# A change to a kernel

A Trainium2 kernel in Tile. Each change is traced through the code before it is run; then its result is given, and at the end why.

## The inputs

From the reference program:

~~~python
D_MODEL = 1024
BATCH = 1
SEQ = 256
DEPTH = 1
D_MIX = 512
N_BRANCH = 3
GLA_HEADS = 4
GLA_DK = 64
GLA_DV = 128
GLA_RANK = 16
GLA_TAU = 16.0
GLA_CHUNK = 64
POOL_WINDOWS = (2, 4, 8, 16)
POOL_GROUPS = 4
POOL_GC = D_MIX // POOL_GROUPS
MOBA_HEADS = 8
MOBA_DH = D_MIX // MOBA_HEADS
MOBA_BLOCK = 256
MOBA_TOPK = 3
MOBA_QBLOCK = 128
D_FF = -(-8 * D_MODEL // (3 * 256)) * 256
EPS = 1e-6
NEG = -1e30
IN_SIZES = (GLA_HEADS * GLA_DK, GLA_HEADS * GLA_DK, GLA_HEADS * GLA_DV, GLA_RANK,
            GLA_HEADS * GLA_DV, D_MIX, D_MIX, D_MIX, D_MIX, N_BRANCH * D_MODEL)
D_IN = sum(IN_SIZES)
CHUNK = 64
NEG_BIG = -1e30
HG_HEADS = 8
HG_DK = 128
HG_DV = 128
HG_QK = HG_HEADS * HG_DK
HG_W = HG_HEADS * HG_DV
ML_HEADS = 4
ML_DQK = 128
ML_DV = 256
ML_CONV = 4
ML_QK = ML_HEADS * ML_DQK
ML_W = ML_HEADS * ML_DV
MB_HEADS = 16
MB_P = 64
MB_GROUPS = 4
MB_N = 128
MB_CONV = 4
MB_W = MB_HEADS * MB_P
MB_CONV_DIM = MB_W + 2 * MB_GROUPS * MB_N
D_FF_2 = 2816
FFN_CONV = 3
def setup_inputs(seed=0):
    out = dict(first_inputs(seed))
    for name, value in second_inputs(seed + 1).items():
        if name != "x":
            out[name + "_2"] = value
    return out
def setup_inputs(seed=0):
    import zlib
    import numpy as np
    out = dict(_drawn_inputs(seed))
    spreads = {}
    factors = {'hg_norm_g_2': 7.161,
     'ml_conv_b_2': 8.0,
     'ml_norm_g_2': 7.109,
     'mb_conv_b_2': 6.664,
     'mb_d_2': 4.949,
     'mb_norm_g_2': 3.735,
     'ffn_conv_b_2': 6.475,
     'norm2_g_2': 5.228}
    for name, (base, spread) in spreads.items():
        noise = np.random.default_rng([zlib.crc32(name.encode()), seed]).standard_normal(out[name].shape)
        drawn = base * np.exp(spread * noise) if base else spread * noise
        out[name] = jnp.asarray(drawn.astype(out[name].dtype))
    for name, factor in factors.items():
        out[name] = (out[name] * factor).astype(out[name].dtype)
    return out
~~~

## The kernel

This version passes the check below. Parts that the changes do not touch are left out, as marked.

~~~python
from contextlib import ExitStack
import numpy as np
import concourse.bass as bass
import concourse.tile as tile
from concourse import mybir
F32 = mybir.dt.float32
F32R = mybir.dt.float32r
U32 = mybir.dt.uint32
I32 = mybir.dt.int32
AF = mybir.ActivationFunctionType
ALU = mybir.AluOpType
AX = mybir.AxisListType
T = 256
D = 1024
KT = 8
DFF = 2816
FT = DFF // 128
EPS = 1e-6
NEG = -1e30
LV = (1, 2, 4, 8, 16)
KB = {8: 6, 16: 8, 256: 6, 384: 5, 512: 3}
WBUF = dict(wr=2, wh=3, wl=3)
NBIG = 10
PP = 4
MOBA_H = 8
NPOW = 1
SPLIT2 = True
NFIRST = 3
def _const_arrays():
    p = np.arange(128)[:, None]
    parts = {}
    parts["ident"] = np.eye(128)
    parts["ones"] = np.ones((128, 1))
    c = np.arange(384)[None, :]
    t = np.where(c < 128, p, p + 128)
    s = np.where(c < 128, c, c - 128)
    alibi = np.where(s <= t, (s - t).astype(np.float64), NEG).astype(np.float32)
    s = np.where(c < 256, p, p + 128)
    t = np.where(c < 256, c, c - 128)
    parts["cmask"] = np.where(s <= t, 0.0, NEG)
    c = np.arange(32)[None, :]
    s = p % 32
    lv = [(s == c)]
    for L in LV:
        lv.append((s // (2 * L) == c // (2 * L)) & ((s // L) % 2 == 0) & ((c // L) % 2 == 1))
    parts["lvl"] = np.concatenate([m.astype(np.float64) for m in lv], 1)
    sel = np.zeros((128, 20))
    for h in range(4):
        sel[h, h] = sel[32 + h, h] = -1.0
    for h in range(16):
        sel[64 + h, 4 + h] = sel[96 + h, 4 + h] = 1.0
    parts["sel"] = sel
    inv = np.zeros((128, 4, 16))
    for g, w in enumerate((2, 4, 8, 16)):
        inv[:, g, :] = 1.0 / np.minimum(np.arange(16) + 1, w)
    parts["inv"] = inv.reshape(128, 64)
    qs = np.zeros((128, 4))
    for h in range(8):
        qs[64 * (h % 2):64 * (h % 2) + 64, h // 2] = 2.0 ** (h + 1) / 8.0
    parts["qs"] = qs
    off, at = {}, 0
    for k, v in parts.items():
        off[k] = (at, v.shape[1])
        at += v.shape[1]
    return np.ascontiguousarray(np.concatenate(list(parts.values()), 1), dtype=np.float32), off, alibi
CONST, CONST_OFF, ALIBI = _const_arrays()
def _vec_list(i):
    f = np.float32
    def ch(a):
        a = np.asarray(a).reshape(-1)
        return a.reshape(-1, 128).T
    def taps(a):
        a = np.asarray(a)
        a = a.reshape(a.shape[-2], -1, 128)
        return a.transpose(2, 1, 0).reshape(128, -1)
# ... lines 76 to 81 left out
    return [
# ... lines 83 to 89 left out
        ("hg_norm", ch(i["hg_norm_g_2"])),
        ("ml_conv_w", taps(i["ml_conv_w_2"])),
        ("ml_conv_b", ch(i["ml_conv_b_2"])),
        ("ml_norm", ch(i["ml_norm_g_2"])),
        ("mb_conv_w", taps(i["mb_conv_w_2"])),
        ("mb_conv_b", ch(i["mb_conv_b_2"])),
        ("mb_d", np.broadcast_to(np.asarray(i["mb_d_2"]).reshape(1, 16), (128, 16))),
        ("mb_norm", ch(i["mb_norm_g_2"])),
# ... lines 98 to 102 left out
VEC_W = dict(norm_mix_pre=8, norm_ffn_pre=8, gla_b_g=2, gla_norm=1,
             pool_scale=4, norm1=8, hg_lb=8, hg_norm=1, ml_conv_w=32, ml_conv_b=8, ml_norm=2,
             mb_conv_w=64, mb_conv_b=16, mb_d=16, mb_norm=8, norm2=8, ffn_conv_w=132, ffn_conv_b=44,
             rows=2)
VEC_OFF = {}
_at = 0
for _k, _v in VEC_W.items():
    VEC_OFF[_k] = (_at, _v)
    _at += _v
VEC_N = _at
IN1 = dict(gq=0, gk=256, gv=512, gg=1024, gr=1040, pu=1552, mq=2064, mk=2576, mv=3088, gt=3600)
IN2 = dict(hq=0, hf=1024, hi=2048, hg=3072, qk=4096, mv=5120, mif=6144, mo=6152, z=7176, xbc=8200,
           dt=10248, gt=10264)
DOWN = ((0, 8), (8, 8), (16, 6))
PIECES = []
PIECE_AT = {}
def _add(key, mat, k0, nk, c0, nc):
    PIECE_AT[key] = len(PIECES)
    PIECES.append((mat, k0, nk, c0, nc))
def _plan():
    def p(blk, name, js):
        for j in js:
            _add((blk + name, j), "w_in" if blk == "1" else "w_in_2", 0, 8, (IN1 if blk == "1" else IN2)[name] + 256 * j, 256)
    def tail(blk, wo, fg, fu, up0, wd):
        for j in range(4):
            _add((blk + "wo", j), wo, 0, 8, 256 * j, 256)
        for j in range(11):
            _add((blk + "fg", j), fg, 0, 8, 256 * j, 256)
            _add((blk + "fu", j), fu, 0, 8, up0 + 256 * j, 256)
        for j in range(4):
            for s, (k0, nk) in enumerate(DOWN):
                _add((blk + "wd", j, s), wd, k0, nk, 256 * j, 256)
    for n in ("mv", "gv", "mq", "mk"):
        p("1", n, range(2))
    _add(("small", 0), "small0", 0, 8, 0, 128)
    p("1", "gq", range(1))
    p("1", "gk", range(1))
    p("1", "gr", range(2))
    p("1", "pu", range(2))
    for b, m, n in (("c", "w_branch_c", 2), ("b", "w_branch_b", 1), ("a", "w_branch_a", 0)):
        p("1", "gt", range(4 * n, 4 * n + 4))
        for j in range(2):
            _add(("1br" + b, j), m, 0, 4, 512 * j, 512)
    tail("1", "w_out", "ffn_w_gate", "ffn_w_up", 0, "ffn_w_down")
    for n in ("hi", "hf", "hq", "hg"):
        p("2", n, range(4))
    _add(("small", 1), "small1", 0, 8, 0, 128)
    for n, k in (("mv", 4), ("mo", 4), ("qk", 4), ("xbc", 8), ("z", 4)):
        p("2", n, range(k))
    for n, (b, m) in enumerate((("h", "w_br_hg_2"), ("m", "w_br_ml_2"), ("s", "w_br_mb_2"))):
        p("2", "gt", range(4 * n, 4 * n + 4))
        for j in range(4):
            _add(("2br" + b, j), m, 0, 8, 256 * j, 256)
    tail("2", "w_out_2", "w_up_2", "w_up_2", DFF, "w_down_2")
_plan()
BIG = {PIECE_AT[k] for b in "12" for k in ((b + "wo", 3), (b + "fg", 0), (b + "fu", 0))} | {PIECE_AT["2hi", 0]}
def pack(inputs):
    i = {k: np.asarray(v) for k, v in inputs.items()}
    small = np.zeros((2, 1024, 128), np.float32)
    m1, m2 = (i[k].reshape(D, -1) for k in ("w_in", "w_in_2"))
    small[0, :, 0:16] = m1[:, IN1["gg"]:IN1["gg"] + 16]
    small[1, :, 0:4] = m2[:, IN2["mif"]:IN2["mif"] + 4]
    small[1, :, 32:36] = m2[:, IN2["mif"] + 4:IN2["mif"] + 8]
    small[1, :, 64:80] = m2[:, IN2["dt"]:IN2["dt"] + 16]
    i["small0"], i["small1"] = small
    w = np.zeros((len(PIECES), 128, 2048), np.float32)
    for n, (mat, k0, nk, c0, nc) in enumerate(PIECES):
        m = i[mat]
        m = m.reshape(m.shape[-2], m.shape[-1])
        blk = m[k0 * 128:(k0 + nk) * 128, c0:c0 + nc].reshape(nk, 128, nc)
        w[n, :, :nk * nc].reshape(128, nk, nc)[:] = blk.transpose(1, 0, 2)
    vec = np.concatenate([np.asarray(v, np.float32) for _, v in _vec_list(i)], 1)
    return {
        "x": np.ascontiguousarray(i["x"].reshape(T, D)),
        "gains": np.concatenate([i[k].reshape(1, D) for k in ("norm_mix_post", "norm_ffn_post", "final_g_2")], 0),
        "xt": np.ascontiguousarray(i["x"].reshape(T, KT, 128).transpose(2, 1, 0)),
        "w": w,
        "vec": np.ascontiguousarray(vec),
        "wg2": np.ascontiguousarray(i["gla_w_g2"].reshape(16, 256)),
        "wpool": np.ascontiguousarray(i["pool_w"].reshape(4, 128, 128).transpose(1, 0, 2)),
        "const": CONST,
        "alibi": ALIBI,
    }
class Prog:
    def __init__(self, ctx, tc, A):
        self.tc, self.nc, self.A = tc, tc.nc, A
        e = ctx.enter_context
        self.cp = e(tc.tile_pool(name="cp", bufs=1))
        self.wp = e(tc.tile_pool(name="wp", bufs=3))
        self.big = e(tc.tile_pool(name="big", bufs=NBIG))
        self.wk = e(tc.tile_pool(name="wk", bufs=2))
        self.pp = e(tc.tile_pool(name="pp", bufs=PP, space=bass.MemoryType.PSUM))
        self.mx = e(tc.tile_pool(name="mx", bufs=8 - PP, space=bass.MemoryType.PSUM))
# ... lines 196 to 200 left out
    def name(self, s="t"):
        self.n += 1
        return f"{s}{self.n}"
    def b8(self, dt=F32, w=2048):
        return self.big.tile([128, 2056], dt, tag="b8", name=self.name("b"))[:, :w]
    def w1(self, w=256):
        return self.wk.tile([128, w], F32, tag=f"k{w}", name=self.name("k"), bufs=KB[w])
    def hold(self):
        return self.wk.tile([128, 512], F32, tag="hold", name=self.name("hold"), bufs=2)
    def ps(self):
        return self.mx.tile([128, 512], F32, tag="mx", name=self.name("m"))
    def pps(self):
        return self.pp.tile([128, 2, T], F32, tag="pp", name=self.name("pp"))
    def v(self, name, j=0, n=1):
        o, w = VEC_OFF[name]
        return self.vec[:, o + j:o + j + n]
    def c(self, name):
        o, w = CONST_OFF[name]
        return self.const[:, o:o + w]
    def act(self, out, in_, func=AF.Copy, **k):
        return self.nc.scalar.activation(out=out, in_=in_, func=func, **k)
    def tt(self, out, a, b, op):
        return self.nc.vector.tensor_tensor(out=out, in0=a, in1=b, op=op)
    def stt(self, out, a, s, b, op0, op1):
        return self.nc.vector.scalar_tensor_tensor(out=out, in0=a, scalar=s, in1=b, op0=op0, op1=op1)
    def ts(self, out, a, s1, s2, op0, op1=None):
        if op1 is None:
            return self.nc.vector.tensor_scalar(out, a, s1, None, op0=op0)
        return self.nc.vector.tensor_scalar(out, a, s1, s2, op0=op0, op1=op1)
    def mm(self, out, lhsT, rhs, start=True, stop=True):
        return self.nc.tensor.matmul(out, lhsT=lhsT, rhs=rhs, start=start, stop=stop)
    def split(self, src, hi, lo, scale=None):
        self.act(hi, src, AF.Copy, scale=1.0 if scale is None else scale)
        if scale is None:
            self.tt(lo, src, hi.bitcast(F32), ALU.subtract)
        else:
            self.stt(lo, src, scale, hi.bitcast(F32), ALU.mult, ALU.subtract)
    def tick(self):
        for f in self.pend:
            f()
        self.pend = []
        for g in list(self.bg):
            if next(g, self) is self:
                self.bg.remove(g)
    def drain(self, gens=None):
        for g in list(self.bg) if gens is None else gens:
            for _ in g:
                pass
            if g in self.bg:
                self.bg.remove(g)
    def start(self, *gens):
        def run():
            for g in gens:
                yield from g
        g = run()
        self.bg.append(g)
        return g
    def setup(self):
        nc, A = self.nc, self.A
        self.x = self.cp.tile([128, 2, D], F32, name="x")
        self.const = self.cp.tile([128, CONST.shape[1]], F32, name="const")
        self.vec = self.cp.tile([128, VEC_N], F32, name="vecs")
        self.wg2 = self.cp.tile([16, 256], F32, name="wg2")
        self.selr = self.cp.tile([128, 20], F32R, name="selr")
        self.mhalf = self.cp.tile([128, 16], F32, name="mhalf")
        self.nc.gpsimd.memset(self.mhalf, -0.5)
        self.sg = self.cp.tile([128, 16], F32, name="sgain")
        self.ident = self.c("ident")
    def load_first(self):
        nc, A = self.nc, self.A
        xt = self.b8().rearrange("p (k t) -> p k t", k=KT)
        nc.sync.dma_start(out=self.vec, in_=A["vec"])
        for q in range(2):
            nc.sync.dma_start(out=xt[:, 4 * q:4 * q + 4], in_=A["xt"][:, 4 * q:4 * q + 4])
        self.fetch(1)
        for t in range(2):
            nc.sync.dma_start(out=self.x[:, t], in_=A["x"][128 * t:128 * t + 128])
        xg = self.r8()
        for k in range(KT):
            self.ts(xg[0][:, k], xt[:, k], self.v("norm_mix_pre", k), None, ALU.mult)
            self.stt(xg[1][:, k], xt[:, k], self.v("norm_mix_pre", k), xg[0][:, k].bitcast(F32), ALU.mult,
                     ALU.subtract)
        return xg
    def load_consts(self):
        nc, A = self.nc, self.A
        nc.sync.dma_start(out=self.const, in_=A["const"])
        nc.sync.dma_start(out=self.wg2, in_=A["wg2"])
        self.act(self.selr, self.c("sel"))
        self.ts(self.sg[:, 0:1], self.v("gla_norm"), 0.5, None, ALU.mult)
        self.ts(self.sg[:, 1:2], self.v("hg_norm"), 0.5, None, ALU.mult)
        self.ts(self.sg[:, 2:4], self.v("ml_norm", 0, 2), 0.5, None, ALU.mult)
        self.ts(self.sg[:, 4:12], self.v("mb_norm", 0, 8), 0.25, None, ALU.mult)
    def load_gain(self, j):
        g = self.b8(w=D)
        self.nc.gpsimd.dma_start(out=g, in_=self.A["gains"][j:j + 1, :].to_broadcast([128, D]))
        return g
    def fetch(self, upto):
        while self.fetched < min(upto, len(PIECES)):
            n = self.fetched
            mat, k0, nk, c0, ncol = PIECES[n]
            w = nk * ncol
            raw = self.wp.tile([128, 2048], F32, tag="wr", name=f"wr{n}", bufs=WBUF["wr"])
            if n in BIG:
                hi, lo = self.b8(F32R), self.b8(F32R)
            else:
                hi = self.wp.tile([128, 2048], F32R, tag="wh", name=f"wh{n}", bufs=WBUF["wh"])
                lo = self.wp.tile([128, 2048], F32R, tag="wl", name=f"wl{n}", bufs=WBUF["wl"])
            half = [(0, w // 2), (w // 2, w)]
            for a, b in half if n == 0 else [(0, w)]:
                self.nc.sync.dma_start(out=raw[:, a:b], in_=self.A["w"][n, :, a:b])
            for a, b in half if n == 0 or SPLIT2 else [(0, w)]:
                self.split(raw[:, a:b], hi[:, a:b], lo[:, a:b])
            self.split_w[n] = tuple(t[:, :w].rearrange("p (k c) -> p k c", k=nk) for t in (hi, lo))
            self.fetched += 1
    def piece(self, key, ahead=2):
        n = PIECE_AT[key]
        self.fetch(n + 1 + ahead)
        return self.split_w.pop(n)
    def three(self, out, pairs, start=True, stop=True, low=0):
        n = len(pairs)
        k = 0
        for i in (0, 1, 2) if low == 0 else (0, 2, 1):
            for (ah, al), (bh, bl) in pairs:
                a, b = ((ah, bh), (ah, bl), (al, bh))[i]
                self.mm(out, a, b, start=start and k == 0, stop=stop and k == 3 * n - 1)
                k += 1
    def mm_tm(self, out, X, t, w, k0=0, start=True, stop=True):
        s = slice(128 * t, 128 * t + 128)
        self.three(out, [((X[0][:, k0 + k, s], X[1][:, k0 + k, s]), (w[0][:, k], w[1][:, k]))
                         for k in range(w[0].shape[1])], start, stop, 1)
    def proj_cm(self, key, X, done):
        wh, wl = self.piece(key)
        nk, ncol = wh.shape[1], wh.shape[2]
        xh, xl = X
        for c0 in range(0, ncol // 128, 2):
            ps = self.pps()
            for c in range(2):
                s = slice(128 * (c0 + c), 128 * (c0 + c + 1))
                self.three(ps[:, c], [((wh[:, k, s], wl[:, k, s]), (xh[:, k], xl[:, k])) for k in range(nk)])
            done(ps, c0)
        self.tick()
    def proj_tm(self, key, X, done):
        w = self.piece(key)
        ps = self.pps()
        for t in range(2):
            self.mm_tm(ps[:, t], X, t, w)
        done(ps)
        self.tick()
    def small_rows(self, j, X):
        h, l = self.piece(("small", j))
        ps = self.ps()
        self.three(ps[:, :T], [((h[:, k], l[:, k]), (X[0][:, k], X[1][:, k])) for k in range(KT)])
        return ps[:, :T]
    def rsq(self, src, mul, total=False):
# ... lines 355 to 372 left out
    def square_sum(self, src, out):
        w = src.shape[1]
        junk = self.w1(512)
        self.nc.scalar.activation(out=junk[:, :w], in_=src, func=AF.Square, accum_out=out)
    def to_km(self, src, gain, t, hi, lo, scale=None):
        n = src.shape[1] // 128
        one = gain.shape[1] == 1
        s = slice(128 * t, 128 * t + 128)
        parts = []
        for q in range(0, n, 4):
            part = src[:, 128 * q:128 * q + 512]
            if scale is not None:
                hn = self.w1(512)
                if q:
                    self.act(hn, part, scale=scale)
                else:
                    self.ts(hn, part, scale, None, ALU.mult)
                part = hn
            parts.append(part)
        def stage():
            banks = []
            for part in parts:
                ps = self.ps().rearrange("p (k t) -> p k t", k=4)
                for k in range(4):
                    self.nc.tensor.transpose(ps[:, k], part[:, 128 * k:128 * k + 128], self.ident)
                banks.append(ps)
            for b, ps in enumerate(banks):
                q = 4 * b
                if one:
                    self.split(ps, hi[:, q:q + 4, s], lo[:, q:q + 4, s], scale=gain)
                else:
                    for k in range(4):
                        self.split(ps[:, k], hi[:, q + k, s], lo[:, q + k, s], scale=gain[:, q + k:q + k + 1])
        return stage
    def x_rstd(self, t):
        ss = self.w1(8)
        for q in range(2):
            self.square_sum(self.x[:, t, 512 * q:512 * q + 512], ss[:, q:q + 1])
        return self.rsq(ss[:, 0:2], 1.0 / D, total=True)
    def make_h(self, t, gain, h, r=None):
        if r is None:
            r = self.x_rstd(t)
        return self.to_km(self.x[:, t], self.v(gain, 0, KT), t, h[0], h[1], scale=r)
    def post_add(self, t, y, ss, gain):
        r = self.rsq(ss, 1.0 / D, total=True)
        for q in range(2):
            d = self.w1(512)
            xs = self.x[:, t, 512 * q:512 * q + 512]
            self.stt(d, y[q], r, gain[:, 512 * q:512 * q + 512], ALU.mult, ALU.mult)
            self.tt(xs, xs, d, ALU.add)
    def new_h(self):
        def one(nm):
            t = self.wk.tile([128, 2048], F32R, tag=nm, name=self.name(nm), bufs=1)
            return t.rearrange("p (k t) -> p k t", k=KT)
        return one("hhi"), one("hlo")
    def new_at(self, n):
        at = []
        for _ in range(n):
            a = self.b8()[:, :1536].rearrange("p (h c) -> p h c", h=4)
            self.nc.gpsimd.memset(a, 0.0)
            at.append(a)
        return at
    def r8(self, n=8):
        if n == 4:
            a = self.b8(F32R).rearrange("p (s k t) -> p s k t", s=2, k=4)
            return a[:, 0], a[:, 1]
        return tuple(self.b8(F32R).rearrange("p (k t) -> p k t", k=n) for _ in range(2))
    def decay_levels(self, order, where, per, Q, K, Fd, at, tots):
        nc = self.nc
# ... lines 442 to 445 left out
        def banks(n, width, body):
            for s0 in range(0, nh, n):
                pv = self.ps()[:, :2 * n * width].rearrange("p (g c) -> p g c", c=width)
                for i in range(n):
                    body(pv, i, *where(order[s0 + i]))
                yield s0, pv
        def small(q):
            def body(pv, i, p, c):
                for t in range(2):
                    for j in range(4):
                        s = slice(128 * t + 32 * j, 128 * t + 32 * j + 32)
                        self.mm(pv[32 * j:32 * j + 32, 2 * i + t], K[p, c, s], q[p, c, s])
            return banks(per, 32, body)
# ... lines 459 to 465 left out
        for i, L in enumerate((1, 2, 4, 8, 16, 32, 64, 128)):
            if L <= 16:
                for s0, pv in small(Q):
                    nc.vector.copy_predicated(av[:, 2 * s0:2 * s0 + 2 * per], lm(i + 1, 2 * per).bitcast(U32), pv)
            elif L == 32:
                if not at:
                    at.extend(self.new_at(nh // 4))
                def body(pv, i, p, c):
                    for t in range(2):
                        for b in range(2):
                            s = 128 * t + 64 * b
                            self.mm(pv[64 * b:64 * b + 32, 2 * i + t], K[p, c, s:s + 32], Q[p, c, s + 32:s + 64])
                for s0, pv in banks(big, 32, body):
                    for b in range(2):
                        self.place(at, s0, 64 * b, 32, 64 * b + 32, pv[64 * b:64 * b + 32])
            elif L == 64:
                def body(pv, i, p, c):
                    for t in range(2):
                        s = 128 * t
                        self.mm(pv[0:64, 2 * i + t], K[p, c, s:s + 64], Q[p, c, s + 64:s + 128])
                for s0, pv in banks(big, 64, body):
                    self.place(at, s0, 0, 64, 64, pv[0:64])
            else:
                wide = lambda pv: pv.rearrange("p (g two) c -> p g (two c)", two=2)
                def body(pv, i, p, c):
                    self.mm(wide(pv)[:, i], K[p, c, 0:128], Q[p, c, 128:256])
# ... lines 492 to 508 left out
        yield
    def place(self, at, s0, p0, np_, c0, src):
        k, n = src.shape[1] // 2, src.shape[2]
        d = at[s0 // 4][p0:p0 + np_, s0 % 4:s0 % 4 + k].rearrange("p h (b c) -> p h b c", b=3)
        self.act(d[:, :, 0:3:2, c0:c0 + n], src.rearrange("p (h b) c -> p h b c", b=2))
    def decay_out(self, order, V, at, gain, SG, Y):
        nh = len(order)
        for t in range(2):
            ss = self.w1(8)
            bank = [self.ps().rearrange("p (h c) -> p h c", c=128) for _ in range(nh // 4)]
            for i, h in enumerate(order):
                a = at[i // 4][:, i % 4]
                o = bank[h // 4][:, h % 4]
                if t == 0:
                    self.mm(o, a[:, 0:128], V[:, 0, h])
                else:
                    self.mm(o, a[:, 128:256], V[:, 0, h], stop=False)
                    self.mm(o, a[:, 256:384], V[:, 1, h], start=False)
# ... lines 527 to 535 left out
        for t in range(2):
# ... lines 537 to 539 left out
            self.to_km(SG[:, t], gain, t, *Y)()
    def silu2(self, out, src):
        w = 1
        for n in src.shape[1:]:
            w *= n
        th = self.w1(w)
        t3 = th if len(src.shape) == 2 else th.rearrange("p (a b) -> p a b", a=src.shape[1])
        self.act(t3, src, AF.Tanh, scale=0.5)
        self.stt(out, t3, 1.0, src, ALU.add, ALU.mult)
    def moba(self, q, k, v, alibi, OH, OL):
# ... lines 550 to 552 left out
        def scores(h):
# ... lines 554 to 563 left out
            for t in range(2):
                nc.scalar.activation(out=s[:, two[t]], in_=s[:, two[t]], func=AF.Exp, bias=m[:, 2 + t:3 + t],
                                     scale=slope, accum_out=m[:, 4 + t:5 + t])
            nc.vector.reciprocal(out=m[:, 6:8], in_=m[:, 4:6])
            for t in range(2):
                self.ts(s[:, two[t]], s[:, two[t]], m[:, 6 + t:7 + t], None, ALU.mult)
            prob[h] = s
        def turn(h):
            s = prob.pop(h)
            tp = self.ps()
            for j in range(3):
                nc.tensor.transpose(tp[:, 128 * j:128 * j + 128], s[:, 128 * j:128 * j + 128], self.ident)
            turned[h] = self.w1(384)
            self.act(turned[h], tp[:, :384])
        def values(h):
            c, p = h // 2, slice(64 * (h % 2), 64 * (h % 2) + 64)
            pt = turned.pop(h)
            if h % 2 == 0:
                po[c] = self.ps()
            self.mm(po[c][p, 0:256], v[:, 0, 64 * h:64 * h + 64], pt[:, 0:256], stop=False)
            self.mm(po[c][p, 128:256], v[:, 1, 64 * h:64 * h + 64], pt[:, 256:384], start=False)
            if h % 2:
                self.split(po.pop(c)[:, :T], OH[:, c], OL[:, c])
        for i in range(MOBA_H + 2):
            for f, h in ((values, i - 2), (turn, i - 1), (scores, i)):
# ... lines 589 to 591 left out
    def pool_mix(self, u, OH, OL):
        nc = self.nc
        wp = self.hold().rearrange("p (g c) -> p g c", g=4)
        nc.gpsimd.dma_start(out=wp, in_=self.A["wpool"])
        a = self.b8().rearrange("p (s k t) -> p s k t", s=2, k=4)
        src, lag = u, 1
        inv = self.c("inv").rearrange("p (g t) -> p g t", g=4)
        for g, w in enumerate((2, 4, 8, 16)):
            dst = a[:, g % 2]
            self.tt(dst[:, g:, lag:], src[:, g:, lag:], src[:, g:, :T - lag], ALU.add)
            self.act(dst[:, g:, :lag], src[:, g:, :lag])
            p = self.w1()
            self.stt(p, dst[:, g], 1.0 / w, u[:, g], ALU.mult, ALU.subtract)
            self.tt(p[:, :w], dst[:, g, :w], inv[:, g, :w], ALU.mult)
            self.tt(p[:, :w], p[:, :w], u[:, g, :w], ALU.subtract)
            yield
            ps = self.ps()
            self.mm(ps[:, :T], wp[:, g], p)
            self.split(ps[:, :T], OH[:, g], OL[:, g], scale=self.v("pool_scale", g))
            src, lag = dst, 2 * lag
    def gla_decay(self, g1ps, Fd):
# ... lines 613 to 615 left out
        ps = self.ps()
# ... lines 617 to 627 left out
    def gates(self, b, gkey, h):
        G = self.b8().rearrange("p (k t) -> p k t", k=8)
        for j in range(4):
            self.proj_cm((gkey, 4 * b + j), h,
                         lambda ps, c0, j=j: self.act(G[:, 2 * j:2 * j + 2], ps, AF.Tanh, scale=0.5))
        return G
    def branch(self, G, nm, Y, mixed=None):
# ... lines 635 to 637 left out
        per = 4 if Y[0].shape[1] == 4 else 2
        def done(ps, c0, j):
            n = per * j + c0
            acc = self.mix[:, n:n + 2]
            if first:
                self.stt(acc, G[:, n:n + 2], 1.0, ps, ALU.add, ALU.mult)
            else:
                t3 = self.w1(512).rearrange("p (a b) -> p a b", a=2)
                self.stt(t3, G[:, n:n + 2], 1.0, ps, ALU.add, ALU.mult)
                self.tt(acc, acc, t3, ALU.add)
            if mixed:
                self.split(acc, mixed[0][:, n:n + 2], mixed[1][:, n:n + 2], scale=0.5)
# ... lines 650 to 653 left out
        def go(j, t):
            if j not in w:
                w[j] = self.piece((key, j), ahead=2 if j == 0 else 0)
            if (t, j // 2) not in y:
                y[t, j // 2] = self.pps().rearrange("p c t -> p (c t)")
            self.mm_tm(y[t, j // 2][:, 256 * (j % 2):256 * (j % 2) + 256], M, t, w[j])
# ... lines 660 to 703 left out
    def turn(self, store, k, t, ps):
        s = self.w1()
        self.act(s, ps)
        def stage():
            if t == 0:
                store[k] = self.ps().rearrange("p (c t) -> p c t", c=2)
            for c in range(2):
                self.nc.tensor.transpose(store[k][:, c, 128 * t:128 * t + 128], s[:, 128 * c:128 * c + 128],
                                         self.ident)
        return stage
    def ffn(self, blk, h, gate, up, rest):
# ... lines 715 to 717 left out
        def pair(j):
            t = self.w1(512)
            self.tt(t.rearrange("p (a b) -> p a b", a=2), got.pop(("fg", j)), got.pop(("fu", j)), ALU.mult)
            if len(f) % 8 == 0:
                self.fcur = (self.b8(F32R), self.b8(F32R))
            o = 256 * (len(f) % 8)
            hi, lo = self.fcur[0][:, o:o + 512], self.fcur[1][:, o:o + 512]
            self.split(t, hi, lo)
            for c in range(2):
                f.append((hi[:, 256 * c:256 * c + 256], lo[:, 256 * c:256 * c + 256]))
        def late():
            for n, k in enumerate(keys):
                kind, j = k[0][1:], k[1]
                got[kind, j] = (gate, up)[n % 2](st[k], j)
                if n % 2:
                    pair(j)
        self.pend.append(late)
        for j in range(1, 11):
            for kind, ev in (("fg", gate), ("fu", up)):
                if (blk + kind, j) in keys:
                    continue
                def done(ps, c0):
                    self.tick()
                    got[kind, j] = ev(ps, j)
# ... lines 742 to 745 left out
    def block1(self, xg):
        four = lambda t: t.rearrange("p (s k t) -> p s k t", s=2, k=4)
        qk = four(self.b8())
        vv = self.b8().rearrange("p (s t c) -> p s t c", s=2, t=2)
        mq, mk, mv, gv = qk[:, 0], qk[:, 1], vv[:, 0], vv[:, 1]
        r = []
        for t in range(2):
            ss = self.w1(8)
            rt = self.cp.tile([128, 1], F32, name=f"r0_{t}")
# ... lines 755 to 757 left out
            r.append(rt)
        def ev_v(dst, j):
            def done(ps):
                for t in range(2):
                    self.act(dst[:, t, 256 * j:256 * j + 256], ps[:, t], scale=r[t])
            return done
        h = self.new_h()
        for j in range(2):
            self.proj_tm(("1mv", j), xg, ev_v(mv, j))
            self.pend.append(self.make_h(j, "norm_mix_pre", h, r[j]))
        for j in range(2):
            self.proj_tm(("1gv", j), xg, ev_v(gv, j))
        o = CONST_OFF["qs"][0]
        def ev_mq(ps, j):
            for c in range(2):
                self.act(mq[:, 2 * j + c], ps[:, c], scale=self.const[:, o + 2 * j + c:o + 2 * j + c + 1])
        for j in range(2):
            self.proj_cm(("1mq", j), h, lambda ps, c0, j=j: ev_mq(ps, j))
        for j in range(2):
            self.proj_cm(("1mk", j), h, lambda ps, c0, j=j: self.act(mk[:, 2 * j:2 * j + 2], ps))
        yc, ya, yb = self.r8(n=4), [], []
        misc = self.b8()
        at = [misc[:, :1536].rearrange("p (h c) -> p h c", h=4)]
        self.nc.gpsimd.memset(misc[:, :1536], 0.0)
        self.nc.gpsimd.dma_start(out=misc[:, 1536:1920], in_=self.A["alibi"])
        moba = self.start(self.moba(mq, mk, mv, misc[:, 1536:1920], *yc))
        g1 = self.small_rows(0, h)
        gl = self.b8().rearrange("p (s c t) -> p s c t", s=4, c=2)
        Fd, GQ, GK = gl[:, 0], gl[:, 1], gl[:, 2]
        gd = self.start(self.gla_decay(g1, Fd))
        self.proj_cm(("1gq", 0), h, lambda ps, c0: self.act(GQ, ps, scale=0.125))
        self.proj_cm(("1gk", 0), h, lambda ps, c0: self.act(GK, ps))
        self.drain([gd])
        wh = lambda hh: (slice(64 * (hh % 2), 64 * (hh % 2) + 64), hh // 2)
        order = (0, 2, 1, 3)
        ga = self.b8()
        gr, pu = ga[:, :1024].rearrange("p (t c) -> p t c", t=2), ga[:, 1024:].rearrange("p (k t) -> p k t", k=4)
        gla = self.start(
            self.decay_levels(order, wh, 2, GQ, GK, Fd, at, gl[:, 3].rearrange("p c t -> p (c t)")),
            self.decay_out(order, gv.rearrange("p t (h c) -> p t h c", c=128), at, self.sg[:, 0:1], gr, ya))
        for j in range(2):
            self.proj_tm(("1gr", j), h, lambda ps, j=j: self.silu2(gr[:, :, 256 * j:256 * j + 256], ps))
        for j in range(2):
            self.proj_cm(("1pu", j), h, lambda ps, c0, j=j: self.act(pu[:, 2 * j:2 * j + 2], ps))
        self.mix = None
        G = self.gates(2, "1gt", h)
        self.drain([moba])
        yb = self.r8(n=4)
        pool = self.start(self.pool_mix(pu, *yb))
        self.branch(G, "1brc", yc)
        G = self.gates(1, "1gt", h)
        self.drain([pool])
        self.branch(G, "1brb", yb)
        G = self.gates(0, "1gt", h)
        self.drain()
        mixed = self.r8()
        self.branch(G, "1bra", ya, mixed)
        g = self.load_gain(0)
        h = self.new_h()
        def chain(t, y):
            ss = self.w1(8)
            for q in range(2):
                self.square_sum(y[q], ss[:, q:q + 1])
            self.post_add(t, y, ss[:, 0:2], g)
            return self.make_h(t, "norm_ffn_pre", h)
        def gate(ps, j):
            s3 = self.w1(512).rearrange("p (a b) -> p a b", a=2)
            self.act(s3, ps, AF.Silu)
            return s3
# ... lines 827 to 829 left out
        h = self.new_h()
        y = self.b8().rearrange("p (t c) -> p t c", t=2)
        ss = [self.w1(8) for _ in range(2)]
        def part(t, j, ps):
            self.act(y[:, t, 256 * j:256 * j + 256], ps)
            self.square_sum(ps, ss[t][:, j:j + 1])
        def chain(t):
            self.post_add(t, [y[:, t, 0:512], y[:, t, 512:1024]], ss[t][:, 0:4], g)
            return self.make_h(t, "norm1", h)
        return h, self.down_tiles("1wd", f, part, chain)
    def conv(self, out, ps, wname, bname, ch, taps):
        w = lambda k: self.v(wname, taps * ch + k)
        self.act(out, ps, AF.Identity, scale=w(taps - 1), bias=self.v(bname, ch))
        for d in range(1, taps):
            self.stt(out[:, d:], ps[:, :T - d], w(taps - 1 - d), out[:, d:], ALU.mult, ALU.add)
    def conv_silu(self, out, ps, wname, bname, ch0, taps):
        u3 = self.w1(512).rearrange("p (a b) -> p a b", a=2)
        for c in range(2):
            self.conv(u3[:, c], ps[:, c], wname, bname, ch0 + c, taps)
        self.silu2(out, u3)
    def lb_consts(self):
        lbt = self.wk.tile([128, 6, 8], F32, tag="lb", name="lbt", bufs=1)
        l = self.v("hg_lb", 0, 8)
        self.tt(lbt[:, 0], l, l, ALU.subtract)
        self.act(lbt[:, 0], lbt[:, 0], AF.Exp)
        self.nc.vector.reciprocal(out=lbt[:, 1], in_=lbt[:, 0])
        self.tt(lbt[:, 1], lbt[:, 0], lbt[:, 1], ALU.mult)
        self.tt(lbt[:, 0], lbt[:, 1], lbt[:, 1], ALU.subtract)
        self.ts(lbt[:, 1], lbt[:, 0], -0.5, 0.5, ALU.mult, ALU.add)
        self.tt(lbt[:, 2], lbt[:, 1], lbt[:, 0], ALU.add)
# ... lines 860 to 862 left out
    def rows(self, ps):
        nc = self.nc
        x = self.w1()
        na = self.w1()
        self.act(x, ps, AF.Identity, bias=self.v("rows", 0))
        self.stt(na, x, -1.0, x, ALU.mult, ALU.min)
        self.act(na, na, AF.Exp)
        self.act(na, na, AF.Ln, bias=1.0)
        R = self.wk.tile([128, T], F32, tag="rowR", name="rowR", bufs=1)
        nc.vector.memset(R, 0.0)
        one = self.wk.tile([16, T], F32, tag="row1", name="row1", bufs=1)
        nc.vector.memset(one, 1.0)
        rt = lambda n: self.wk.tile([n, T], F32, tag="rowt", name=self.name("rowt"), bufs=3)
        lf, Fc, g = rt(4), rt(4), rt(4)
        self.stt(lf, x[32:36], 0.0, na[32:36], ALU.min, ALU.subtract)
        nc.vector.tensor_tensor_scan(Fc, one[0:4], lf, 0.0, ALU.mult, ALU.add)
        self.tt(R[0:4], x[0:4], Fc, ALU.subtract)
        nc.vector.tensor_tensor_scan(g, R[0:4], R[0:4], 0.0, ALU.max, ALU.max)
        self.tt(R[32:36], Fc, g, ALU.add)
        B = self.wk.tile([128, T], F32R, tag="rowB", name="rowB", bufs=1)
        self.ts(B, R, 0.0, None, ALU.mult)
        self.split(g, B[0:4], B[32:36])
        yield
        dt, da, cum = rt(16), rt(16), rt(16)
        self.stt(dt, x[64:80], 0.0, na[64:80], ALU.max, ALU.add)
        al = self.wk.tile([16, 2], F32, tag="rowa", name="rowa", bufs=1)
        o = VEC_OFF["rows"][0]
        self.act(al[:, 0:1], self.vec[64:80, o + 1:o + 2], AF.Exp)
        self.ts(al[:, 1:2], al[:, 0:1], -1.0, None, ALU.mult)
        self.ts(da, dt, al[:, 1:2], None, ALU.mult)
        nc.vector.tensor_tensor_scan(cum, one, da, 0.0, ALU.mult, ALU.add)
        self.act(R[64:80], cum)
        self.act(R[96:112], dt)
        self.split(cum, B[64:80], B[96:112])
        yield
        ct = self.ps()
        cols = self.wk.tile([128, 2, 128], F32, tag="rowc", name="rowc", bufs=1)
        for i in range(2):
            nc.tensor.transpose(ct[:, 128 * i:128 * i + 128], R[:, 128 * i:128 * i + 128], self.ident)
        self.act(cols, ct[:, :256].rearrange("p (a b) -> p a b", a=2))
        self.ts(cols[:, :, 64:80], cols[:, :, 64:80], -1.0, None, ALU.mult)
        em = self.wk.tile([128, 8], F32, tag="rowe", name="rowe", bufs=1)
        self.act(em.rearrange("p (t h) -> p t h", t=2), cols[:, :, 32:36], AF.Exp, scale=-1.0)
        self.rB, self.rcols, self.em = B, cols, em
        yield
    def row_bc(self, j):
        ps = self.ps()
        self.mm(ps[:, :T], self.selr[:, j:j + 1].to_broadcast([128, 128]), self.rB)
        return ps
    def causal_w(self, j, col):
        msk = self.c("cmask")
        bc = self.row_bc(j)
        w = self.w1(384)
        for i, (a, b, c) in enumerate(((0, 256, 0), (256, 384, 128))):
            self.stt(w[:, a:b], bc[:, c:256], self.rcols[:, i, col:col + 1], msk[:, a:b], ALU.add, ALU.min)
        self.act(w, w, AF.Exp)
        return w
    def mlstm(self, q, k, v, SO, Y):
        nc = self.nc
        dn = self.wk.tile([128, 5, 8], F32, tag="mdn", name="mdn", bufs=1)
        prob = {}
        def scores(h):
            w = self.causal_w(h, h)
            st = self.ps()
            self.mm(st[:, 0:256], k[:, h, 0:128], q[:, h, 0:256])
            self.mm(st[:, 256:384], k[:, h, 128:256], q[:, h, 128:256])
            self.stt(w, st[:, :384], 0.25 * 128 ** -0.5, w, ALU.mult, ALU.mult)
            prob[h] = w
        def values(h):
            s = prob.pop(h)
            for t in range(2):
                nm = self.ps()
                if t == 0:
                    self.mm(nm[:, 0:257], s[:, 0:128], v[:, 0, h])
                else:
                    self.mm(nm[:, 0:257], s[:, 128:256], v[:, 0, h], stop=False)
                    self.mm(nm[:, 0:257], s[:, 256:384], v[:, 1, h], start=False)
                i = 4 * t + h
                self.square_sum(nm[:, 0:256], dn[:, 1, i:i + 1])
                self.ts(dn[:, 0, i:i + 1], nm[:, 256:257], 1.0, None, ALU.mult)
                o = SO[:, t, 256 * h:256 * h + 256]
                self.stt(o, o, 1.0, nm[:, 0:256], ALU.add, ALU.mult)
        for i in range(5):
            if i:
                values(i - 1)
            if i < 4:
                scores(i)
            yield
        self.stt(dn[:, 2], dn[:, 0], -1.0, dn[:, 0], ALU.mult, ALU.max)
        self.tt(dn[:, 2], dn[:, 2], self.em, ALU.max)
        nc.vector.reciprocal(out=dn[:, 3], in_=dn[:, 2])
        self.tt(dn[:, 4], dn[:, 1], dn[:, 3], ALU.mult)
        self.tt(dn[:, 4], dn[:, 4], dn[:, 3], ALU.mult)
        r = self.rsq(dn[:, 4], 1.0 / 256)
        self.tt(dn[:, 3], r, dn[:, 3], ALU.mult)
        yield
        for t in range(2):
            for h in range(4):
                o = SO[:, t, 256 * h:256 * h + 256]
                self.act(o, o, scale=dn[:, 3, 4 * t + h:4 * t + h + 1])
        yield
        Y.extend(self.r8())
        for t in range(2):
            self.to_km(SO[:, t], self.ml_gain, t, *Y)()
            yield
    def ssd(self, xs, Bm, Cm, SZ, Y):
        nc = self.nc
        xd = self.b8().rearrange("p (t h c) -> p t h c", t=2, h=16)
        yd = self.b8().rearrange("p (t h c) -> p t h c", t=2, h=16)
        for t in range(2):
            for q in range(2):
                tp = self.ps()
                for c in range(4):
                    nc.tensor.transpose(tp[:, 128 * c:128 * c + 128], xs[:, 4 * q + c, 128 * t:128 * t + 128], self.ident)
                tv = tp.rearrange("p (h c) -> p h c", h=8)
                hs = slice(8 * q, 8 * q + 8)
                dt = self.rcols[:, t, 96 + 8 * q:104 + 8 * q]
                self.tt(xd[:, t, hs], tv, dt[:, :, None].to_broadcast([128, 8, 64]), ALU.mult)
                d = self.v("mb_d", 8 * q, 8)
                self.tt(yd[:, t, hs], tv, d[:, :, None].to_broadcast([128, 8, 64]), ALU.mult)
                yield
        ss = self.wk.tile([128, 8], F32, tag="sss", name="sss", bufs=1)
        cb, ms, py = {}, {}, {}
        def weights(h):
            g = h // 4
            if h % 4 == 0:
                cb[g] = self.ps()
                self.mm(cb[g][:, 0:256], Bm[:, g, 0:128], Cm[:, g, 0:256])
                self.mm(cb[g][:, 256:384], Bm[:, g, 128:256], Cm[:, g, 128:256])
            w = self.causal_w(4 + h, 64 + h)
            self.stt(w, w, 0.25, cb[g][:, :384], ALU.mult, ALU.mult)
            ms[h] = w
        def values(h):
            g = h // 4
            if h % 4 == 0:
                py[g] = self.ps().rearrange("p (t c) -> p t c", t=2)
            m, c = ms.pop(h), slice(64 * (h % 4), 64 * (h % 4) + 64)
            self.mm(py[g][:, 0, c], m[:, 0:128], xd[:, 0, h])
            self.mm(py[g][:, 1, c], m[:, 128:256], xd[:, 0, h], stop=False)
            self.mm(py[g][:, 1, c], m[:, 256:384], xd[:, 1, h], start=False)
            if h % 4 == 3:
                d = self.w1(512).rearrange("p (t c) -> p t c", t=2)
                self.tt(d, py[g], yd[:, :, 4 * g:4 * g + 4].rearrange("p t h c -> p t (h c)"), ALU.add)
                z = SZ[:, :, 256 * g:256 * g + 256]
                self.tt(z, z, d, ALU.mult)
                for t in range(2):
                    self.square_sum(SZ[:, t, 256 * g:256 * g + 256], ss[:, 4 * t + g:4 * t + g + 1])
        for i in range(0, 18, 2):
            for h in (i - 2, i - 1):
                if h >= 0:
                    values(h)
            for h in (i, i + 1):
                if h < 16:
                    weights(h)
            yield
        r = self.rsq(ss, 1.0 / (256 * 16))
        for t in range(2):
            for g in range(4):
                z = SZ[:, t, 256 * g:256 * g + 256]
                self.act(z, z, scale=r[:, 4 * t + g:4 * t + g + 1])
        yield
        Y.extend(self.r8())
        for t in range(2):
            self.to_km(SZ[:, t], self.sg[:, 4:12], t, *Y)()
            yield
    def block2(self, h, rest):
        eight = lambda t: t.rearrange("p (k t) -> p k t", k=8)
        tm = lambda t: t.rearrange("p (t c) -> p t c", t=2)
        self.lb_consts()
        self.ml_gain = self.cp.tile([128, 8], F32, name="mlg")
        self.ts(self.ml_gain.rearrange("p (h e) -> p h e", e=2), self.v("ml_norm", 0, 2)[:, None, :].to_broadcast([128, 4, 2]),
                0.5, None, ALU.mult)
        V = tm(self.b8())
        keys = [("2hi", j) for j in range(3)]
        self.first_tm(keys, h, lambda k, t, ps: self.act(V[:, t, 256 * k[1]:256 * k[1] + 256], ps) and None, rest)
        self.proj_tm(("2hi", 3), h, lambda ps: self.act(V[:, :, 768:1024], ps))
        Fd, K, Q = eight(self.b8()), eight(self.b8()), eight(self.b8())
        def ev_f(ps, c0, j):
            th = self.w1(512)
            self.act(th.rearrange("p (a b) -> p a b", a=2), ps, AF.Tanh, scale=0.5)
            for c in range(2):
                n = 2 * j + c
                lb = lambda i: self.lb[:, i, n:n + 1]
                a = th[:, T * c:T * c + T]
                self.ts(Fd[:, n], a, lb(1), lb(2), ALU.mult, ALU.add)
                self.ts(K[:, n], a, lb(4), lb(3), ALU.mult, ALU.add)
        for j in range(4):
            self.proj_cm(("2hf", j), h, lambda ps, c0, j=j: ev_f(ps, c0, j))
        for j in range(4):
            self.proj_cm(("2hq", j), h, lambda ps, c0, j=j: self.silu2(Q[:, 2 * j:2 * j + 2], ps))
        SG = tm(self.b8())
        at, yh, ym, ys = [], [], [], []
        hgrn = self.start(
            self.decay_levels(range(8), lambda hh: (slice(0, 128), hh), 8, Q, K, Fd, at, self.b8()),
            self.decay_out(range(8), V.rearrange("p t (h c) -> p t h c", c=128), at, self.sg[:, 1:2], SG, yh))
        for j in range(4):
            self.proj_tm(("2hg", j), h, lambda ps, j=j: self.silu2(SG[:, :, 256 * j:256 * j + 256], ps))
        self.start(self.rows(self.small_rows(1, h)))
        MV = self.b8(w=2056).rearrange("p (t h c) -> p t h c", t=2, h=4)
        self.nc.gpsimd.memset(MV[:, :, :, 256:257], 1.0)
        for j in range(4):
            self.proj_tm(("2mv", j), h, lambda ps, j=j: self.act(MV[:, :, j, 0:256], ps))
        SO = tm(self.b8())
        for j in range(4):
            self.proj_tm(("2mo", j), h, lambda ps, j=j: self.act(SO[:, :, 256 * j:256 * j + 256], ps, AF.Tanh, scale=0.5))
        qk = eight(self.b8())
        for j in range(4):
            self.proj_cm(("2qk", j), h, lambda ps, c0, j=j: self.conv_silu(
                qk[:, 2 * j:2 * j + 2], ps, "ml_conv_w", "ml_conv_b", 2 * j, 4))
        self.drain([hgrn])
        mlstm = self.start(self.mlstm(qk[:, 0:4], qk[:, 4:8], MV, SO, ym))
        xs, bcm = eight(self.b8()), eight(self.b8())
        for j in range(8):
            dst = xs if j < 4 else bcm
            self.proj_cm(("2xbc", j), h, lambda ps, c0, j=j, dst=dst: self.conv_silu(
                dst[:, 2 * (j % 4):2 * (j % 4) + 2], ps, "mb_conv_w", "mb_conv_b", 2 * j, 4))
        SZ = tm(self.b8())
        for j in range(4):
            self.proj_tm(("2z", j), h, lambda ps, j=j: self.silu2(SZ[:, :, 256 * j:256 * j + 256], ps))
        self.drain([mlstm])
        ssd = self.start(self.ssd(xs, bcm[:, 0:4], bcm[:, 4:8], SZ, ys))
        self.mix = None
        G = self.gates(0, "2gt", h)
        self.branch(G, "2brh", yh)
        G = self.gates(1, "2gt", h)
        self.branch(G, "2brm", ym)
        G = self.gates(2, "2gt", h)
        self.drain()
        mixed = self.r8()
        self.branch(G, "2brs", ys, mixed)
        h = self.new_h()
        def chain(t, y):
            for q in range(2):
                xs = self.x[:, t, 512 * q:512 * q + 512]
                self.tt(xs, xs, y[q], ALU.add)
            return self.make_h(t, "norm2", h)
        rest = self.out_tiles("2wo", mixed, chain, None)
        def ev(ps, n0):
            s3 = self.w1(512).rearrange("p (a b) -> p a b", a=2)
            for c in range(2):
                self.conv(s3[:, c], ps[:, c], "ffn_conv_w", "ffn_conv_b", n0 + c, 3)
            return s3
        def gate(ps, j):
            s3 = ev(ps, 2 * j)
            self.act(s3, s3, AF.Silu)
            return s3
        f = self.ffn("2", h, gate, lambda ps, j: ev(ps, FT + 2 * j), rest)
        return f
    def final(self, f, out):
        g = self.load_gain(2)
        def part(t, j, ps):
            xs = self.x[:, t, 256 * j:256 * j + 256]
            self.tt(xs, xs, ps, ALU.add)
        def chain(t):
            r = self.x_rstd(t)
            for q in range(2):
                s = slice(512 * q, 512 * q + 512)
                y = self.w1(512)
                self.stt(y, self.x[:, t, s], r, g[:, s], ALU.mult, ALU.mult)
                (self.nc.scalar if q else self.nc.sync).dma_start(out=out[128 * t:128 * t + 128, s], in_=y)
            return lambda: None
        self.down_tiles("2wd", f, part, chain)()
    def run(self, out):
        self.setup()
        xg = self.load_first()
        self.load_consts()
        h, rest = self.block1(xg)
        f = self.block2(h, rest)
        self.final(f, out)
def kernel(**inputs):
    import concourse.bacc as bacc
    from concourse.bass_utils import run_bass_kernel_spmd
    arrays = pack(inputs)
    nc = bacc.Bacc("TRN2", target_bir_lowering=False, num_devices=1)
    aps = {k: nc.dram_tensor(k, a.shape, mybir.dt.from_np(a.dtype), kind="ExternalInput").ap()
           for k, a in arrays.items()}
    out = nc.dram_tensor("out", (T, D), F32, kind="ExternalOutput").ap()
    with tile.TileContext(nc) as tc, ExitStack() as ctx:
        Prog(ctx, tc, aps).run(out)
    r = run_bass_kernel_spmd(nc, [arrays], core_ids=[0])
    return r.results[0]["out"].reshape(1, T, D)
~~~

## The check

Each version is built for the chip and then run in the instruction-level simulator with its race detector on. The run must end, and the outputs must be finite and agree with the reference within bounds. A version can fail by a data race, a semaphore race, a deadlock, NaN or inf, wrong values, a read of memory that it has not written, or a refusal by the build. The simulator fills memory that was never written with NaN and refuses most reads of bytes that still belong to an earlier tile. Tile gives a tile its slot at its first write; tiles of one tag take their slots in the order in which the code first writes them, while other ready work may be reordered; a deadlock over slots is found when the kernel is built. The race detector takes semaphore waits and drains, with what follows from them, as order. Queue order serves between TensorE's matmuls and transposes, except in the row-tile case below; on another engine it does not order a compute instruction's write after an earlier compute instruction's read, whatever the distance. It also counts as data races, when nothing orders them, two engines on one PSUM bank and 32-partition quadrant, reads included; two matmuls from different row tiles of one tiling mode into one bank and quadrant; and two Pool instructions in which different Q7 cores both read or both write the same 16 partitions, the cores being counted from each operand's start partition. A wait on an engine's compute instruction covers its earlier compute instructions. Most reads of SBUF or PSUM bytes last written under another tensor's name are refused, padding included.

## Change 1, to the kernel above

~~~diff
--- before.py
+++ after.py
@@ -18,7 +18,7 @@
 EPS = 1e-6
 NEG = -1e30
 LV = (1, 2, 4, 8, 16)
-KB = {8: 6, 16: 8, 256: 6, 384: 5, 512: 3}
+KB = {8: 6, 16: 8, 256: 8, 384: 5, 512: 2}
 WBUF = dict(wr=2, wh=3, wl=3)
 NBIG = 10
 PP = 4
~~~

### Trace

1. The diff has one hunk, the dictionary `KB`. The 256 entry goes from 6 to 8 and the 512 entry from 3 to 2. `w1` reads it in `self.wk.tile([128, w], F32, tag=f"k{w}", ..., bufs=KB[w])`, so the slot counts of SBUF tags `k256` and `k512` change. No PSUM bank, semaphore, shape or index changes.

2. Space. A `k256` slot is 256 * 4 = 1024 bytes per partition, so two more cost 2048. A `k512` slot is 512 * 4 = 2048 bytes, and one is removed. The net is 0 bytes, so the SBUF total stays as in the passing code.

3. `k256` with 8 slots. Users are `pool_mix` (`p = self.w1()`), `turn` (`s = self.w1()`) and `rows` (`x`, `na`). Each tile is written before it is read under its own name: `self.act(s, ps)` precedes the transposes, for example. More slots only loosen the waits. This part closes.

4. `k512` with 2 slots: which places hold more than one tile at a time?
 - `square_sum`: `junk` only, free after its activation.
 - `branch`: `t3` only, written by `stt` and read by `tt`.
 - `post_add`: `d` only, per trip of `q`.
 - `ssd`: `d` is last read by `self.tt(z, z, d, ALU.mult)`, then `junk` follows. One at a time.
 - `conv_silu`: `u3` is live, and `silu2` computes w = 2 * 256 = 512 and takes `th`. That makes two, and the output is a `b8` view. It fits exactly.
 - `to_km` with a scale and n = 8: `hn` for q = 0 and q = 4, both held in `parts` until `stage` transposes them. That makes two, with no third in the function.

5. Can the two held `hn` tiles block something before their stage? In block 1, `self.pend.append(self.make_h(j, "norm_mix_pre", h, r[j]))` is followed by `proj_tm`, whose `done` is `ev_v`. It writes `mv` or `gv` and takes no `k512`, and then `tick` runs the stage. That case closes. The `out_tiles`, `down_tiles` and `first_tm` cases turn on left-out lines and are not judged.

6. Block 1's FFN. `gate` takes `s3` (one `k512`), and `pair` takes `t` (a second). The `up` function passed there is left out, so the count is at least two and remains open.

7. Block 2's FFN is printed. `ev` begins `s3 = self.w1(512)...` and returns it. `gate` calls `ev(ps, 2 * j)` and applies Silu in place. `up` is `lambda ps, j: ev(ps, FT + 2 * j)`, again a fresh `k512`. `pair(j)` then does `t = self.w1(512)` and `self.tt(t..., got.pop(("fg", j)), got.pop(("fu", j)), ALU.mult)`.

8. The slots by hand, in `late` for j = 0. With n even, the gate tile G0 is first written by `conv`'s activation and takes slot A. With n odd, the up tile U0 takes slot B. `pair(0)` follows, and the multiply is the first write of t0. It needs a `k512` slot while reading G0 and U0. A is released only after G0's last accessor and B only after U0's, and for both that accessor is this same multiply. With three slots t0 took C; with two there is none.

9. Could reordering or an earlier release help? The multiply is one instruction, its output is a separate tile rather than `s3` in place, and popping the dictionary entry releases nothing before the read. First writes within a tag follow code order, G0, U0, t0, so no later tile can supply a slot. If other tiles still occupied slots at that point, it would only be tighter. The wait is therefore on itself. Trips j = 1 to 10 also keep `got[kind, j] = ev(ps, j)`; part of that closure is left out, but the `late` path already decides it. `late` is queued by `self.pend.append(late)`. Its `keys` list is left out, but any pair processed by either path goes through `pair` with two `ev` tiles.

10. Weighing. The extra `k256` slots and the space sum are harmless. `conv_silu` and `to_km` fit two slots. The three-tile multiply in block 2's `pair` cannot get its output slot on any schedule. A cycle over slots is found while the kernel is built, ahead of any race or value check. Any shortage in the unseen lines, such as block 1's tile functions, would be of the same kind and would come earlier. The forecast is a slot deadlock at build.

Verdict before the run: it deadlocks (chance of passing: 2 in 100).

### Result

The version deadlocked.

~~~text
DeadlockException: Deadlock detected!
Tile k694_10973 (needed by I-10974, InstTensorTensor from kernel.py::223) is waiting for a slot of tag 'k512' of pool 'wk' (bufs=2); all of that tag's slots are held by k692_10958, k693_10966.
Tile pp707_11204 (needed by I-11205, InstMatmult from kernel.py::231) is waiting for a slot of tag 'pp' of pool 'pp' (bufs=4); all of that tag's slots are held by pp691_10907, pp700_11006, pp702_11071, pp705_11139.
Tile wh150_11265 (needed by I-11268, InstActivation from kernel.py::221) is waiting for a slot of tag 'wh' of pool 'wp' (bufs=3); all of that tag's slots are held by wh147_11064, wh148_11132, wh149_11197.
Tile wr152_11399 (needed by I-11402, InstDMACopy from kernel.py::310) is waiting for a slot of tag 'wr' of pool 'wp' (bufs=2); all of that tag's slots are held by wr150_11264, wr151_11329.
If the tiles on a line above must be live at the same time, raise bufs= for their tag or give some of them another tag.
  line 1140, in kernel: with tile.TileContext(nc) as tc, ExitStack() as ctx:
~~~

## Trying a fix

Steps 7 and 8 found it: k692 and k693 are the gate and up tiles, k694 the product of `pair`, with 512 at bufs=2. The product must reuse a live slot; the gate tile serves, being a printed `k512` tile in both blocks, so both new counts stay.

~~~diff
--- before.py
+++ after.py
@@ -717,6 +717,7 @@
         self.first_tm(keys, h, lambda k, t, ps: self.turn(st, k, t, ps), rest)
         def pair(j):
-            t = self.w1(512)
-            self.tt(t.rearrange("p (a b) -> p a b", a=2), got.pop(("fg", j)), got.pop(("fu", j)), ALU.mult)
+            t3 = got.pop(("fg", j))
+            self.tt(t3, t3, got.pop(("fu", j)), ALU.mult)
+            t = t3.rearrange("p a b -> p (a b)")
             if len(f) % 8 == 0:
                 self.fcur = (self.b8(F32R), self.b8(F32R))
~~~

The multiply now needs no third `k512` slot. It frees the up tile, whose slot serves the next gate tile, and `split` frees the product for the next up tile. Input and output match element for element, and the space total is unchanged. The message stops in block 2's FFN, so earlier two-slot uses likely cleared. The remaining risks are left-out scheduling in `ffn` and the later `down_tiles`, where the printed `final` needs at most two output tiles. Chance of passing: 91 in 100.

The patched version passed the check.

The pass confirms that the in-place product cures the fault; the patched version was not run on a chip. Both counts of the change stay, and no order beyond the reuse is added. "The product must reuse a live slot" is too strong: a slot of another tag, such as `b8`, could also hold it, though no run tried that. The forecast guessed at left-out lines of `ffn` and `down_tiles`; the pass shows no deadlock there.

## Why change 1 failed

The rule comes from the message, "all of that tag's slots are held": a tag needs at least as many slots as one instruction has live tiles of it. The multiply in `pair` read two `k512` tiles in block 2 and wrote a third. Before the change `512: 3` covered exactly that. The repair lowers the need to two by writing the product over the gate tile, which is not used again after the multiply.

On a chip. The build stops while the instructions are being ordered, so no program exists and nothing reaches a chip.

The trace in hindsight. The forecast was right. Step 8 decided it, and step 2's net of 0 bytes holds. Step 6 left block 1's FFN open because its up function is not printed. The result settles that it was no earlier stop, since pieces 150 and 152 lie beyond block 1's 71 pieces. The message names no stop in step 5's unjudged callers either, and the patched version passed with `512: 2`, so two slots serve them as well. Steps 8 and 9 relied on left-out lines for `keys`, but the numbering from pp691 to pp700 fits fg 0, fu 0 and fg 1 being in it. Step 9's point that the output was "a separate tile rather than `s3` in place" is the one the patched version changes.

To carry over. When a change lowers the slot count of a tag, find the instruction with the most distinct tiles of that tag among its inputs and output, following helpers that return such tiles; the count must be at least that many. That is a lower bound. Tiles that are still to be read when another tile of the tag must be written first also count.
